# A change to a kernel

A Trainium2 kernel in Tile. Each change is traced through the code before it is run; then its result is given, and at the end why.

## The inputs

From the reference program:

~~~python
D_MODEL = 1024
BATCH = 1
SEQ = 256
DEPTH = 2
NSA_HEADS = 8
NSA_KV_GROUPS = 2
NSA_HPG = NSA_HEADS // NSA_KV_GROUPS
NSA_HEAD_DIM = 64
NSA_WIDTH = NSA_HEADS * NSA_HEAD_DIM
NSA_KV_WIDTH = NSA_KV_GROUPS * NSA_HEAD_DIM
NSA_N_KV = 6
CMP_BLOCK = 32
CMP_STRIDE = 16
SEL_BLOCK = 64
SEL_TOP_N = 16
WINDOW = 512
NSA_QBLOCK = 64
POOL_WINDOWS = (2, 4, 8, 16)
POOL_GROUPS = len(POOL_WINDOWS)
POOL_WIDTH = D_MODEL - NSA_WIDTH
POOL_GROUP_DIM = POOL_WIDTH // POOL_GROUPS
A_IN = NSA_WIDTH + NSA_N_KV * NSA_KV_WIDTH + 3 * NSA_HEADS + POOL_WIDTH
GLA_HEADS = 4
GLA_KEY_WIDTH = D_MODEL // 2
GLA_VAL_WIDTH = D_MODEL
GLA_DK = GLA_KEY_WIDTH // GLA_HEADS
GLA_DV = GLA_VAL_WIDTH // GLA_HEADS
GLA_GATE_RANK = 16
GLA_TAU = 16.0
GLA_CHUNK = 64
C_IN = 2 * GLA_KEY_WIDTH + 2 * GLA_VAL_WIDTH + GLA_GATE_RANK
D_FF = 4 * D_MODEL
N_EVEN = (DEPTH + 1) // 2
N_ODD = DEPTH // 2
ALPHA = (2 * DEPTH) ** 0.25
BETA = (8 * DEPTH) ** -0.25
LN_EPS = 1e-5
MASK_VALUE = -1e30
DEPTH_2 = 1
def setup_inputs(seed=0):
    out = dict(first_inputs(seed))
    for name, value in second_inputs(seed + 1).items():
        if name != "x":
            out[name + "_2"] = value
    return out
def setup_inputs(seed=0):
    import zlib
    import numpy as np
    out = dict(_drawn_inputs(seed))
    spreads = {}
    factors = {'a_cmp_pos': 8.0,
     'a_cmp_b1': 21.903,
     'c_gate_b': 5.487,
     'dn_norm_g_2': 2.846,
     'sgu_ln_g_2': 6.026,
     'sgu_ln_b_2': 37.303,
     'spatial_b_2': 2.9,
     'router_group_b_2': 6.204,
     'router_expert_b_2': 32.968,
     'ln2_b_2': 2.858}
    for name, (base, spread) in spreads.items():
        noise = np.random.default_rng([zlib.crc32(name.encode()), seed]).standard_normal(out[name].shape)
        drawn = base * np.exp(spread * noise) if base else spread * noise
        out[name] = __import__('jax').numpy.asarray(drawn.astype(out[name].dtype))
    for name, factor in factors.items():
        out[name] = (out[name] * factor).astype(out[name].dtype)
    return out
~~~

## The kernel

This version passes the check below. Parts that the changes do not touch are left out, as marked.

~~~python
import math
from contextlib import ExitStack
import concourse.bass as bass
import concourse.tile as tile
from concourse import mybir
from concourse._compat import with_exitstack
F32 = mybir.dt.float32
F16 = mybir.dt.float16
I32 = mybir.dt.int32
AF = mybir.ActivationFunctionType
OP = mybir.AluOpType
AX = mybir.AxisListType
WS = 256.0
IWS = 1.0 / WS
# ... lines 15 to 19 left out
class Plan:
# ... lines 21 to 26 left out
    TICK, BUSY = 10240 / 3, 1280.0
    TABLES = {AF.Exp: (0,), AF.Tanh: (0, 10), AF.Gelu: (10,), AF.Ln: (5,)}
    LOAD = 1283.0
    TURN = 105.0
# ... lines 31 to 38 left out
    def __init__(self, nc):
# ... lines 40 to 43 left out
        self.slots = {}
# ... lines 45 to 52 left out
        self.wait, self.margin, self.patient = 100.0, 50, ("DVE",)
# ... lines 54 to 58 left out
        self.keep, self.calm, self.leak, self.cap = None, 100.0, 0.55, 350.0
        self.began = {}
        self.took = {}
        self.PE = self._Engine(self, "PE", nc.tensor)
# ... lines 63 to 66 left out
    def tile(self, shape, name, dtype, tag, slots, psum=False, lead=None):
        handle = (bass.PSumTensorHandle if psum else bass.SBTensorHandle)(f"{name}_v{len(self.tile_tag)}", list(shape), dtype)
        size = mybir.dt.size(dtype)
        for d in shape[1:]:
            size *= d
        if slots is None:
            self.units[handle.name] = next(k for k in (1, 2, 4) if size <= 1024 * k)
            slots = 0
        slots = tuple(range(slots)) if isinstance(slots, int) else tuple(slots)
        n0, _, b0 = self.caps.get(tag, (0, psum, 0))
        self.caps[tag] = (max(n0, max(slots, default=-1) + 1), psum, max(b0, -(-size // 4) * 4))
        self.tile_tag[handle.name] = tag
        self.slots[handle.name] = slots
# ... lines 80 to 82 left out
    def branch(self, flag, bound, body):
        self.flags.append((flag, bound))
        self.segment += 1
        body()
        self.segment += 1
    def _place(self, ap):
# ... lines 89 to 91 left out
        at = self.slot[ap.tensor.name]
        base = self.phys["H", at // 4][:, 256 * (at % 4):] if tag == "H" else self.phys[tag, at]
        if ap.dtype != F32:
            base = base.bitcast(ap.dtype)
        pitch, old = base.ap[0][0], ap.ap[0][0]
        return bass.AP(tensor=base.tensor, offset=base.offset + ap.offset // old * pitch + ap.offset % old,
                       ap=[[pitch, ap.ap[0][1]]] + [list(d) for d in ap.ap[1:]])
    @staticmethod
    def _region(ap):
        t = ap.tensor
        pitch = ap.ap[0][0]
        size = mybir.dt.size(ap.dtype)
# ... lines 104 to 110 stand in the diff
    @staticmethod
    def _free(ap):
        n = 1
        for d in ap.shape[1:]:
            n *= d
        return n
    @staticmethod
    def _run(ap, first):
        n = 1
        for step, count in reversed([d for d in ap.ap[first:] if d[1] > 1]):
            if step != n:
                break
            n *= count
        return n * mybir.dt.size(ap.dtype)
    def _cost(self, eng, method, out, ins, kwargs):
        n = self._free(out)
        if eng == "PE":
            mv = ins[1] if method == "matmul" else ins[0]
            n = self._free(mv) if method == "matmul" else mv.shape[0]
            if mv.dtype == F32:
                if method == "transpose":
                    return 0.85 * n, 0
                return (1.705 * n if n >= 128 else 216.0 if self._free(ins[0]) > 64 else 109.0), 1.667 * n * ins[0].shape[0] / 128
            if method == "transpose":
                return max(27.0, 2.5 + 0.4167 * n), 0
            return max(27.0, 2.5 + 0.4167 * n), 0.4167 * n * ins[0].shape[0] / 128
        psum = any(self._is_psum(a) for a in ins)
        if eng == "ACT":
            return (52.0 if psum else 95.0) + (185.0 if "accum_out" in kwargs else 0.0) + 0.833 * n, 0
        if ins:
            n = max(n, self._free(ins[0]))
        if eng == "DVE":
            fast = method in ("tensor_copy", "tensor_scalar", "memset") and not psum
            col = any(isinstance(kwargs.get(k), bass.AP) for k in ("scalar", "scalar1")) or (
                method == "tensor_scalar" and any(self._free(a) == 1 for a in ins[1:]))
# ... lines 146 to 150 left out
        run = min(self._run(out, 1), self._run(ins[0], 0))
        return 60.0, max(0.4375 * out.nbytes() / run, out.nbytes() / (360.0 if run >= 512 else 180.0))
    def add(self, eng, method, fn, args, kwargs):
        aps = [a for a in args if isinstance(a, bass.AP)]
        named = {k: v for k, v in kwargs.items() if isinstance(v, bass.AP)}
        if "out" in named:
            outs = [named.pop("out")]
        else:
            outs = [aps.pop(0)]
        if "accum_out" in named:
            outs.append(named.pop("accum_out"))
        order = ("lhsT", "in_", "in0", "data0", "rhs", "in1", "identity")
        ins = aps + [named[k] for k in order if k in named] + [v for k, v in named.items() if k not in order]
        me = len(self.ops)
        dur, xfer = self._cost(eng, method, outs[0], ins, kwargs)
        preds, firsts = {}, []
        acc = [(a, False) for a in ins] + [(a, True) for a in outs]
        for ap, wr in acc:
# ... lines 169 to 197 stand in the diff
                         eng == "PE" and ins[0].dtype == F32, table, self.urgent, mode))
    def order(self):
        import heapq
        import numpy as np
        ops = self.ops
        n = len(ops)
        left = [len(o[6]) for o in ops]
        succ = [[] for _ in range(n)]
        uses, queue, born = {}, {}, {}
        for i, o in enumerate(ops):
# ... lines 208 to 211 left out
            for t in o[7]:
                born[t] = i
                for b in self.slots[t] if self.caps[self.tile_tag[t]][1] else (0,):
# ... lines 215 to 240 left out
        size = [0] * (self.segment + 1)
        for o in ops:
            size[o[10]] += 1
        seg, done_to = 0, size[0]
        now = bw = self.makespan = start = 0.0
        array, loaded = 15, None
        fast, at, seen = False, 0, 0.0
        issued, warm, prior = 0, 0, -1
        shape, self.turns, since_other = (128, 128), 0, 1e18
        since = level = last = 0.0
        pe_left = [sum(1 for o in ops if o[0] == "PE" and o[10] == g) for g in range(self.segment + 1)]
# ... lines 252 to 256 left out
        def first(key, t):
# ... lines 258 to 265 left out
        def fit(t):
# ... lines 267 to 304 left out
            half = [u for u in spots if k == 1 and (m >> (u & 2)) & 3 != 3]
            return 4 * best + (half or spots)[0]
        new_at = {}
        def take(i):
            new, taken = {}, []
            for t in ops[i][8]:
                if t not in slot:
                    at = fit(t)
# ... lines 313 to 331 left out
        def clock():
            nonlocal fast, at, seen
            tick = int(now // self.TICK)
            if tick != at:
                fast, at, seen = tick == at + 1 and seen >= self.BUSY, tick, 0.0
        def flow(work):
            nonlocal level, last
            level = min(level - self.leak * (now - last), self.cap) + work
            last = now
# ... lines 341 to 343 left out
        while issued < n:
# ... lines 345 to 354 left out
            while moved:
                moved = False
                for e in ready:
# ... lines 358 to 373 left out
                    if e == "PE" and pick is None and prior >= 0 and ops[prior + 1:prior + 2]:
                        twin = (ops[prior + 1][9], prior + 1)
                        if ops[prior + 1][0] == "PE" and not ops[prior + 1][11] & array and twin in ready[e] and take(twin[1]):
# ... lines 377 to 394 left out
                    while pick is None and ready[e] and len(skipped) < 48:
# ... lines 396 to 399 left out
                        if e == "ACT" and ops[top[1]][13] and loaded not in ops[top[1]][13]:
                            late = late or top
                            skipped.append(top)
                            continue
# ... lines 404 to 415 left out
                    if pick is None:
                        continue
# ... lines 418 to 420 left out
                        dur += self.LOAD
                    if e == "PE":
                        c = ops[pick][11]
                        prior = pick
                        clock()
                        turn = self.TURN if ops[pick][15] != shape else 0.0
                        if turn:
# ... lines 428 to 434 stand in the diff
                        else:
                            array |= c
                            dur = 56.0 if ops[pick][12] else 27.0
                        if not fast:
                            dur *= 2
                        dur += turn
                    self.began[pick] = now
# ... lines 442 to 461 left out
            if self.keep and busy["PE"] <= now and pe_left[seg] and seg % 2 == 0 and any(x[1] < 2 for x in events):
# ... lines 463 to 466 left out
                elif level < 0 and free["P"] and self.began.get(self.keep[1], 1e9) + 500 < now:
# ... lines 468 to 474 left out
                    array = 15
# ... lines 476 to 480 left out
            if not events:
                if issued == done_to:
                    continue
                stuck = [(e, [(i, sorted(ops[i][8] - slot.keys())) for _, i in sorted(ready[e])[:3]]) for e in ready]
                raise RuntimeError(f"no instruction can go: {stuck}, free {free} {heap}")
            now = events[0][0]
            while events and events[0][0] <= now:
                _, kind, i = heapq.heappop(events)
# ... lines 489 to 512 left out
    def issue(self, tc, sbuf, psum):
        order = self.order()
        self.phys = {}
        for tag, slot in sorted({(self.tile_tag[t], k // 4 if t in self.units else k) for t, k in self.slot.items()}):
            _, ps, size = self.caps[tag]
            self.phys[tag, slot] = (psum if ps else sbuf).tile([128, size // 4], F32, name=f"{tag}_{slot}")
        def emit(seg):
            now = 0
            for i in order:
                if i < 0:
                    if seg == now:
                        ap = self.phys[self.keep[0], 0].bitcast(F16)[:, 0:128]
                        tc.nc.tensor.matmul(self.phys["P", ~i][:, 0:128], ap, ap, start=True, stop=True)
                    continue
                now = self.ops[i][10]
                _, fn, args, kwargs = self.ops[i][:4]
# ... lines 529 to 532 left out
        for b, (flag, bound) in enumerate(self.flags):
            value = tc.nc.values_load(self._place(flag))
            with tc.If(value > bound):
                emit(2 * b + 1)
            emit(2 * b + 2)
@with_exitstack
def block_kernel(ctx: ExitStack, tc: tile.TileContext, I: dict, out: bass.AP, dbg=None, stop=None):
    nc = tc.nc
    plan = Plan(nc)
# ... lines 542 to 547 stand in the diff
    psum = ctx.enter_context(tc.tile_pool(name="psum", bufs=1, space=bass.MemoryType.PSUM))
    def dump(name, ap):
        if dbg is not None and name in dbg:
            SP.dma_start(dbg[name], ap)
    def PS(name, banks, dtype=F32):
        return plan.tile([128, 512 if dtype == F32 else 1024], name, dtype, "P", banks, psum=True)
    def K(shape, name, dtype=F32):
        return plan.tile(shape, name, dtype, "k_" + name, 1)
    def A(shape, name, dtype=F32):
        return plan.tile(shape, name, dtype, "H", None)
    def F(shape, name, dtype=F32):
        return plan.tile(shape, name, dtype, "H", None)
    def B(shape, name, dtype=F32):
        return plan.tile(shape, name, dtype, "H", None)
    def C(shape, name, dtype=F32):
        return plan.tile(shape, name, dtype, "H", None)
    def sm(shape, name, dtype=F32, bufs=2):
        return plan.tile(shape, name, dtype, "s_" + name, bufs)
    def bcast_row(src, n):
        return bass.AP(tensor=src.tensor, offset=src.offset, ap=[[0, 128], [1, n]])
    def h4v(ap, n=4):
        return ap.rearrange("p (h t) -> p h t", h=n)
    def bc_free(col, n):
        return col[:, :, None].to_broadcast([col.shape[0], col.shape[1], n])
    def bc_mid(m, n):
        return m[:, None, :].to_broadcast([m.shape[0], n, m.shape[1]])
    LO, HI = (0, 1, 2, 3), (4, 5, 6, 7)
    R = (slice(0, 64), slice(64, 128))
    plan.reserve = dict(P=1)
    plan.blocks = 47
    plan.line = dict(staged="expert", expert="expert")
    plan.quota = dict(stage=14, split=18, staged=12, expert=28, parts=24)
# ... lines 580 to 588 left out
    def like(ap, dst):
        return by_tile(ap) if len(dst.shape) > len(ap.shape) else ap
    class Unit:
        def __init__(self, kp):
            self.kp, self.parts = kp, []
        def at(self, part, k, cols=slice(None)):
            return self.parts[k // self.kp][part][:, k % self.kp, cols]
    def load_unit(srcs, kt, n, name):
        unit = Unit(max(k for k in (1, 2, 4) if k <= kt and k * n <= 1024))
        for k0 in range(0, kt, unit.kp):
            kp = unit.kp
            st = plan.tile([128, kp, n], name + "_s", F32, "H", None, lead=lead[0])
            for src, c0 in srcs:
                SP.dma_start(st[:, :, c0:c0 + src.shape[1]], src[128 * k0:128 * (k0 + kp)].rearrange("(k p) n -> p k n", p=128))
            hl = plan.tile([128, 2, kp, n], name + "_p", F16, "H", None, lead=lead[1])
            h, l = hl[:, 0], hl[:, 1]
            for k in range(kp):
                for c0 in range(0, n, 512):
                    cs = slice(c0, min(n, c0 + 512))
# ... lines 608 to 623 left out
        S.activation(wh, w, AF.Copy, scale=WS)
        V.scalar_tensor_tensor(out=wl, in0=w, scalar=WS, in1=wh, op0=OP.mult, op1=OP.subtract)
        return Pair(wh, wl)
    def formB(po, us, c0, c1, xt, ts=slice(0, 256)):
# ... lines 628 to 637 left out
    def formA(po, us, c0, c1, xt, i, k0=0, first=True, last=True):
# ... lines 639 to 653 left out
    def chunkB(us, xt, banks, name, halves=False, cols=(0, 128, 256, 384)):
# ... lines 655 to 661 left out
        else:
            for m in range(2):
                p = PS(name, banks)
                for mm in range(2):
                    c0 = cols[2 * m + mm]
# ... lines 667 to 675 left out
        V.tensor_tensor(ol, ps, oh, op=OP.subtract)
# ... lines 677 to 683 left out
    def load_gb(g, b, alloc=None):
        alloc = alloc or A
        gt, bt = alloc([128, 1024], "lng"), alloc([128, 1024], "lnb")
# ... lines 687 to 691 left out
    def norm_stats(y, eps):
        st, mv, rs = sm([128, 2, 6], "bns"), sm([128, 2], "bnm"), sm([128, 2], "bnr")
# ... lines 694 to 700 left out
        cs = slice(512 * c, 512 * (c + 1))
        V.scalar_tensor_tensor(out=x[:, cs], in0=y[:, cs], scalar=mean, in1=gb[0][:, cs], op0=OP.subtract, op1=OP.mult)
        V.scalar_tensor_tensor(out=x[:, cs], in0=x[:, cs], scalar=rs, in1=gb[1][:, cs], op0=OP.mult, op1=OP.add)
    def norm(y, gb, eps, x):
        mean, rs = norm_stats(y, eps)
# ... lines 706 to 735 left out
        acc = [None, None]
# ... lines 737 to 777 left out
    ones = K([128, 128], "ones", F16)
    plan.keep = ("k_ones", len(plan.ops))
# ... lines 780 to 788 left out
        G.affine_select(out=m, in_=m, pattern=[[1 if flip else -1, 128]], compare_op=cmp, fill=fill,
                        base=0, channel_multiplier=-1 if flip else 1)
# ... lines 791 to 801 left out
    G.affine_select(out=amask[:, 128:256], in_=amask[:, 128:256], pattern=[[-1, 128]], compare_op=OP.is_ge,
                    fill=NEG, base=0, channel_multiplier=1)
# ... lines 804 to 813 left out
    G.iota(inv, pattern=[[0, 4], [1, 16]], base=1, channel_multiplier=0, allow_small_or_imprecise_dtypes=True)
# ... lines 815 to 817 left out
    ALPHA = 4.0 ** 0.25
    ALPHA2 = 2.0 ** 0.25
    def nsa_layer(x, xt):
# ... lines 821 to 873 left out
        vt, gt = [], []
# ... lines 875 to 998 left out
        U, R = A([128, 4, 256], "U"), A([128, 4, 256], "R")
# ... lines 1000 to 1067 left out
        S.activation(la, la, AF.Exp, scale=-1.0)
        S.activation(la, la, AF.Ln, bias=1.0)
        V.scalar_tensor_tensor(out=la.rearrange("p h t -> p (h t)"), in0=z.rearrange("p h t -> p (h t)"), scalar=0.0,
                               in1=la.rearrange("p h t -> p (h t)"), op0=OP.min, op1=OP.subtract)
# ... lines 1072 to 1078 left out
        S.activation(eb, bc, AF.Exp, scale=1.0 / 16.0)
        S.activation(en, bc, AF.Exp, scale=-1.0 / 16.0)
# ... lines 1081 to 1083 left out
        S.activation(el, el, AF.Exp, scale=1.0 / 16.0)
# ... lines 1085 to 1168 left out
    def mixer(x, xt, then=None):
# ... lines 1170 to 1204 left out
        V.scalar_tensor_tensor(out=g[:, 0], in0=pv[:, :, 0:8], scalar=IWS, in1=bc_mid(al[:, 1], 2), op0=OP.mult, op1=OP.add)
        S.activation(b, pv[:, :, 8:16], AF.Tanh, scale=0.5 * IWS)
        V.tensor_scalar(b, b, 0.5, 0.5, op0=OP.mult, op1=OP.add)
# ... lines 1208 to 1210 left out
        V.scalar_tensor_tensor(out=g[:, 2], in0=g[:, 0], scalar=0.0, in1=g[:, 1], op0=OP.max, op1=OP.add)
        V.scalar_tensor_tensor(out=g[:, 3], in0=g[:, 2], scalar=-1.0, in1=bc_mid(al[:, 0], 2), op0=OP.mult, op1=OP.mult)
# ... lines 1213 to 1433 left out
        gT = new_xt("sgT", alloc=F, tiles=False)
        for c in range(2):
            su = load_k8(win, 4112 + 512 * c, 512, f"su{c}")
            for m in range(2):
                p = PS("psu", FB)
                for mm in range(2):
                    c0 = 128 * (2 * m + mm)
# ... lines 1441 to 1444 left out
                for mm in range(2):
# ... lines 1446 to 1448 left out
                    for i in range(2):
                        po = p[:, 256 * mm + 128 * i:256 * mm + 128 * (i + 1)]
# ... lines 1451 to 1489 left out
    def moe():
        wr = B([128, 8, 20], "wr")
        SP.dma_start(wr[:, :, 0:4], I["router_group_w_2"][0].rearrange("(k p) n -> p k n", p=128))
        SP.dma_start(wr[:, :, 4:20], I["router_expert_w_2"][0].rearrange("(k p) n -> p k n", p=128))
# ... lines 1494 to 1500 left out
        for j in range(2):
            V.tensor_tensor(wgb[:, j], wr, bc_free(gbc[:, j], 20), op=OP.mult)
        one = B([128, 128], "one")
        G.memset(one, 1.0)
        p = PS("pwr", HI)
        wsum = sm([128, 2, 20], "wsum", bufs=1)
        V.tensor_reduce(wsum, wgb.rearrange("p j k n -> p j n k"), axis=AX.X, op=OP.add)
# ... lines 1508 to 1510 left out
        pm, cb, G16 = [], [], []
        mk, xs = [], []
        flag = sm([1, 1], "flag", I32, bufs=1)
        def route(i, y, gb, eps, name):
            p = PS("prt", HI)
            yt = B([128, 8, 128], "yt")
            for b in range(2):
                pt = PS("ptr", ((0, 1), (2, 3))[i])
                for j in range(4):
                    k = 4 * b + j
                    PE.transpose(pt[:, 128 * j:128 * (j + 1)], y[:, 128 * k:128 * (k + 1)], ident)
                S.activation(yt[:, 4 * b:4 * b + 4], h4v(pt), AF.Copy)
                for k in range(4 * b, 4 * b + 4):
                    PE.matmul(p[:, 0:20], yt[:, k], wgb[:, 0, k], start=(k == 0), stop=(k == 7))
            mean, rs = norm_stats(y, eps)
            nrs = sm([128, 1], "nrs")
            V.tensor_scalar(nrs, rs, -1.0, None, op0=OP.mult)
            plan.urgent = i in URGENT
# ... lines 1529 to 1531 left out
            plan.shift = SHIFT if i == 0 else 0
            lg5 = h4v(lg, 5)
            vj, vi = (a.to_broadcast([128, 5, 4, 4]) for a in (lg5[:, :, None, :], lg5[:, :, :, None]))
            cmp, eq, rank = sm([128, 5, 4, 4], "cmp"), sm([128, 5, 4, 4], "ceq"), sm([128, 5, 4], "rank")
            V.tensor_tensor(cmp, vj, vi, op=OP.is_gt)
            V.tensor_tensor(eq, vj, vi, op=OP.is_equal)
            V.tensor_tensor(eq, eq, before[:, None].to_broadcast([128, 5, 4, 4]), op=OP.mult)
            V.tensor_tensor(cmp, cmp, eq, op=OP.add)
            V.tensor_reduce(rank, cmp, axis=AX.X, op=OP.add)
            w = sm([128, 20], "rw")
            gm_, gs, go, ge, wt = w[:, 0:1], w[:, 1:2], w[:, 4:8], w[:, 8:12], w[:, 12:16]
            V.tensor_scalar(go, rank[:, 0], 0.0, None, op0=OP.is_equal)
            m16 = sm([128, 16], "mk", F16)
# ... lines 1545 to 1568 stand in the diff
            for c in range(2):
                cs = slice(512 * c, 512 * (c + 1))
                norm_half(y, mean, rs, gb, x, c)
                S.activation(xh[:, cs], x[:, cs], AF.Copy)
                G.tensor_tensor(xl[:, cs], x[:, cs], xh[:, cs], op=OP.subtract)
            xs.append((xh, xl))
            lge, top, o1, o2 = h4v(lg[:, 4:20]), sm([128, 2, 4], "top"), sm([128, 4, 4], "o1"), sm([128, 4, 4], "o2")
            for r, o in ((0, o1), (1, o2)):
                V.tensor_scalar(o, rank[:, 1:5], float(r), None, op0=OP.is_equal)
                oh = sm([128, 4, 4], "oh")
                V.tensor_tensor(oh, lge, o, op=OP.mult)
                V.tensor_reduce(top[:, r], oh, axis=AX.X, op=OP.add)
            V.tensor_reduce(gm_, lg[:, 0:4], axis=AX.X, op=OP.max)
# ... lines 1582 to 1590 left out
            V.tensor_tensor(o1, o1, bc_free(ge, 4), op=OP.mult)
            V.tensor_tensor(o2, o2, bc_free(wt, 4), op=OP.mult)
            c = sm([128, 16], "cb")
            V.tensor_tensor(h4v(c), o1, o2, op=OP.add)
            ch, cl = sm([128, 16], "cbh", F16), sm([128, 16], "cbl", F16)
            V.tensor_copy(ch, c)
            V.tensor_tensor(cl, c, ch, op=OP.subtract)
            cb.append((c, ch, cl))
            plan.shift = 0
            return x
        return route, lambda x: experts(x, xs, pm, cb, G16, flag)
# ... lines 1602 to 1607 stand in the diff
            banks = (0, 1, 5, 6, 7) if a == 0 else (5, 6, 7)
            for dh in range(4):
                xd = A([128, 2, 2, 128 * np_], "xg", F16) if f16 else A([128, 2, 128 * np_], "xg")
                for dt in range(2):
# ... lines 1612 to 1621 stand in the diff
                            V.tensor_copy(dst, p)
# ... lines 1623 to 1644 stand in the diff
            for n in range(2):
                S.activation(hl[:, 0, n], t[:, n], AF.Copy, scale=WS)
                V.scalar_tensor_tensor(out=hl[:, 1, n], in0=t[:, n], scalar=WS, in1=hl[:, 0, n], op0=OP.mult, op1=OP.subtract)
            return hl
        def load_up(q, f16):
            gu = {}
            for k0 in range(0, 8, 2):
                for e in range(2):
                    t = plan.tile([128, 2, 512], "gu", F32, "H", None, lead="staged" if f16 else "expert")
# ... lines 1654 to 1657 left out
                    if f16:
                        hl = split(t, "guh")
                        ts = [hl[:, 0], hl[:, 1]]
                    for k in range(2):
                        gu[k0 + k, e] = [a[:, :, 256 * k:256 * (k + 1)] for a in ts]
            return gu
        def load_down(q):
            du = {}
            for c in range(2):
                for e in range(2):
                    t = plan.tile([128, 2, 512], "ed", F32, "H", None, lead="staged" if q in DOWN16 else "expert")
                    SP.dma_start(t, wd[2 * q + e, :, 512 * c:512 * (c + 1)].rearrange("(f p) n -> p f n", p=128))
                    if q in DOWN16:
                        t = split(t, "edh")
                    for f in range(2):
                        du[c, f, e] = (t[:, 0, f], t[:, 1, f]) if q in DOWN16 else (t[:, f],)
            return du
        def products(po, lhs, rhs, first, last):
            pairs = [(0, 0), (0, 1), (1, 0)][:3 if len(lhs[0]) == 2 else 1]
            for n, (a, b) in enumerate(pairs):
                for e in range(2):
                    PE.matmul(like(po[half[e]], rhs[e][b]), lhs[e][a], rhs[e][b], start=(first and n == 0), stop=(last and n == len(pairs) - 1),
                              skip_group_check=True)
        for q in range(8):
            qa, qb, up16 = next(g for g in GROUPS if q < g[1])
            if q == qa:
                xg, gT, cws = gather(qa, qb, up16)
            if q == 0:
                acc = [[PS("acc", ((0, 1), (2, 3))[i]) for c in range(2)] for i in range(2)]
            q4, f16 = q - qa, up16
            gu = load_up(q, up16)
            pg = PS("peg", (4, 5))
            for k in range(8):
                lhs = []
                for e in range(2):
                    cs = slice(64 * (2 * q4 + e), 64 * (2 * q4 + e + 1))
                    xd = xg[k // 2]
                    lhs.append((xd[:, 0, k % 2, cs], xd[:, 1, k % 2, cs]) if f16 else (xd[:, k % 2, cs],))
                products(pg, lhs, [gu[k, e] for e in range(2)], k == 0, k == 7)
            t1 = C([128, 256], "t1")
            S.activation(t1, pg[:, 0:256], AF.Tanh, scale=0.5 * IWS if f16 else 0.5)
            V.scalar_tensor_tensor(out=t1, in0=t1, scalar=1.0, in1=pg[:, 0:256], op0=OP.add, op1=OP.mult)
            V.scalar_tensor_tensor(out=t1, in0=t1, scalar=cws[:, q4:q4 + 1], in1=pg[:, 256:512], op0=OP.mult, op1=OP.mult)
            du = load_down(q)
            plan.shift = LATER if q == 6 else 0
            f16 = q in DOWN16
            p = PS("peh", (6, 7))
            for f in range(2):
                PE.transpose(p[:, 128 * f:128 * (f + 1)], t1[:, 128 * f:128 * (f + 1)], ident)
            pv = h4v(p[:, 0:256], 2)
            if f16:
                hT = C([128, 2, 2, 128], "hT", F16)
                split_ps(pv, hT[:, 0], hT[:, 1])
            else:
# ... lines 1712 to 1717 stand in the diff
                    lhs = [(hT[:, 0, f, half[e]], hT[:, 1, f, half[e]]) if f16 else (hT[:, f, half[e]],) for e in range(2)]
                    products(py, lhs, [du[c, f, e] for e in range(2)], f == 0, f == 1)
# ... lines 1720 to 1729 stand in the diff
        def rest():
            xt = new_xt("x5U")
            for i in range(2):
# ... lines 1733 to 1739 stand in the diff
            sel = [A([16, 8, 128], "sel") for _ in range(2)]
            for q in range(2):
                G.memset(sel[q], 1.0)
                G.affine_select(out=sel[q], in_=sel[q], pattern=[[-1, 8], [0, 128]], compare_op=OP.is_equal, fill=0.0,
                                base=-8 * q, channel_multiplier=1)
            acc2 = [[PS("acc2", ((0, 1), (2, 3))[i]) for c in range(2)] for i in range(2)]
            for e in range(16):
                gu = [load_unit([(wg[e, 512 * u:512 * (u + 1), :], 0)], 4, 256, f"eg{u}") for u in range(2)]
                uu = [load_unit([(wu[e, 512 * u:512 * (u + 1), :], 0)], 4, 256, f"eu{u}") for u in range(2)]
                du = load_unit([(wd[e], 0)], 2, 1024, "ed")
# ... lines 1750 to 1752 left out
                S.activation(cbt, pc[:, 0:256], AF.Copy, scale=0.5 * IWS * IWS)
                pg, pu = PS("peg", HI), PS("peu", HI)
                h = Pair(B([128, 2, 256], "eh", F16), B([128, 2, 256], "el", F16))
                for po, wt in ((pg, gu), (pu, uu)):
                    for f in range(2):
                        formB(po[:, 256 * f:256 * (f + 1)], wt, 128 * f, 128 * (f + 1), xt)
                t1 = B([128, 2, 256], "t1")
                S.activation(t1, h4v(pg, 2), AF.Tanh, scale=0.5 * IWS)
                V.scalar_tensor_tensor(out=t1, in0=t1, scalar=1.0, in1=h4v(pg, 2), op0=OP.add, op1=OP.mult)
                V.tensor_tensor(t1, t1, h4v(pu, 2), op=OP.mult)
                V.tensor_tensor(t1, t1, bc_mid(cbt, 2), op=OP.mult)
                S.activation(h.h, t1, AF.Copy)
                V.tensor_tensor(h.l, t1, h.h, op=OP.subtract)
                for i in range(2):
                    ts = slice(128 * i, 128 * (i + 1))
                    for c in range(2):
                        cs = slice(512 * c, 512 * (c + 1))
                        for k in range(2):
                            PE.matmul(acc2[i][c], h.h[:, k, ts], du.at(0, k, cs), start=(e == 0 and k == 0), stop=False)
                            PE.matmul(acc2[i][c], h.h[:, k, ts], du.at(1, k, cs), start=False, stop=False)
                            PE.matmul(acc2[i][c], h.l[:, k, ts], du.at(0, k, cs), start=False, stop=(e == 15 and k == 1))
            for i in range(2):
                for c in range(2):
                    cs = slice(512 * c, 512 * (c + 1))
                    V.scalar_tensor_tensor(out=y[i][:, cs], in0=acc2[i][c], scalar=IWS / ALPHA2, in1=y[i][:, cs],
                                           op0=OP.mult, op1=OP.add)
            finish()
        def finish():
            for i in range(2):
                xo = A([128, 1024], "xo")
                norm(y[i], gb, EPS / (ALPHA2 * ALPHA2), xo)
                for c in range(2):
# ... lines 1785 to 1791 stand in the diff
        m_gt = tri("m_gt", OP.is_gt, chunk=True, dtype=F16)
        m_full = tri("m_full", OP.is_ge, flip=True, dtype=F16)
        msel = K([128, 2, 128], "msel", F16)
        G.memset(msel, 0.0)
        G.memset(msel[0:64, 0], 1.0)
        G.memset(msel[64:128, 1], 1.0)
        ones1 = K([1, 128], "ones1", F16)
# ... lines 1799 to 1806 stand in the diff
                        channel_multiplier=0)
        c_gt, c_incl = K([128, 64], "c_gt", F16), K([128, 64], "c_incl", F16)
        c_inclf, c_id = K([128, 64], "c_inclf"), K([128, 64], "c_id")
        for r in R:
            for dst, src in ((c_gt, m_gt), (c_incl, m_incl), (c_inclf, m_incl), (c_id, ident)):
                G.tensor_copy(dst[r], src[r, r])
        ip, ifr = K([128, 1], "ip", I32), B([128, 64], "ifr", I32)
        G.iota(ip, pattern=[[0, 1]], base=0, channel_multiplier=1)
        G.iota(ifr, pattern=[[1, 64]], base=0, channel_multiplier=0)
        V.tensor_scalar(ip, ip, 63, None, op0=OP.bitwise_and)
        lev, lev1t = K([128, 6, 64], "lev", F16), K([128, 64], "lev1t", F16)
# ... lines 1818 to 1828 left out
        V.tensor_tensor(lev, ff, bc_free(pf[:, :, 0], 64), op=OP.is_equal)
# ... lines 1830 to 1834 left out
        V.tensor_scalar(lev1t, ff[:, 0], pf[:, 1, 1:2], None, op0=OP.is_equal)
    m_incl = m_gt = m_full = msel = c_gt = c_incl = c_inclf = c_id = lev = lev1t = ones1 = before = identh = slot1 = None
    def run():
        xs, xts = nsa_layer(x, xt)
        for i in range(2):
            dump(f"x1_{i}", xs[i])
        if stop == "nsa":
            return
        xs, xts = mlp(I["mlp_w1"][0], I["mlp_w2"][0], xs, xts, ALPHA, I["ln2_g"][0], I["ln2_b"][0], "x2")
        for i in range(2):
            dump(f"x2_{i}", xs[i])
# ... lines 1846 to 1848 left out
        xs, xts = gla_layer(xs, xts)
        for i in range(2):
            dump(f"x3_{i}", xs[i])
        if stop == "gla":
            return
        xs, xts = mlp(I["mlp_w1"][1], I["mlp_w2"][1], xs, xts, ALPHA, I["ln2_g"][1], I["ln2_b"][1], "x4")
        for i in range(2):
            dump(f"x4_{i}", xs[i])
# ... lines 1857 to 1859 left out
        xs, xts = mixer(xs, xts, route)
        for i in range(2):
            dump(f"x5_{i}", xs[i])
# ... lines 1863 to 1875 left out
def kernel(**inputs):
# ... lines 1877 to 1883 left out
    for name in _INS:
        a = _np.ascontiguousarray(inputs[name])
        arrays[f"in_{name}_dram"] = a
        args[name] = nc.dram_tensor(f"in_{name}_dram", a.shape, _mybir.dt.from_np(a.dtype), kind="ExternalInput").ap()
# ... lines 1888 to 1892 left out
~~~

## The check

Each version is built for the chip and then run in the instruction-level simulator with its race detector on. The run must end, and the outputs must be finite and agree with the reference within bounds. A version can fail by a data race, a semaphore race, a deadlock, NaN or inf, wrong values, a read of memory that it has not written, or a refusal by the build. The simulator fills memory that was never written with NaN and refuses most reads of bytes that still belong to an earlier tile. Tile gives a tile its slot at its first write; tiles of one tag take their slots in the order in which the code first writes them, while other ready work may be reordered; a deadlock over slots is found when the kernel is built.

## Change 1, to the kernel above

~~~diff
--- before.py
+++ after.py
@@ -104,7 +104,12 @@
         p0 = ap.offset // pitch
         lo = ap.offset % pitch
         hi = lo + sum((n - 1) * s for s, n in ap.ap[1:]) + 1
-        return t.name, p0, p0 + ap.ap[0][1], lo * size, hi * size
+        period = None
+        if len(ap.ap) == 3 and ap.ap[2][0] == 1 and ap.ap[2][1] < ap.ap[1][0]:
+            step, run = ap.ap[1][0], ap.ap[2][1]
+            if lo % step + run <= step:
+                period = (step * size, lo % step * size, (lo % step + run) * size)
+        return t.name, p0, p0 + ap.ap[0][1], lo * size, hi * size, period
     def _is_psum(self, ap):
         tag = self.tile_tag.get(ap.tensor.name)
         return tag is not None and self.caps[tag][1]
@@ -169,29 +174,33 @@
             name = ap.tensor.name
             if name not in self.tile_tag:
                 continue
-            _, p0, p1, lo, hi = self._region(ap)
+            _, p0, p1, lo, hi, period = self._region(ap)
             if self.caps[self.tile_tag[name]][1]:
-                p0, p1, lo, hi = 0, 128, 0, 2048
+                p0, p1, lo, hi, period = 0, 128, 0, 2048, None
             h = self.hist.get(name)
             if h is None:
                 h = self.hist[name] = []
                 firsts.append(name)
             keep = []
             for e in h:
-                op, w, a0, a1, b0, b1 = e
+                op, w, a0, a1, b0, b1, ph = e
+                if period and ph and period[0] == ph[0] and (period[2] <= ph[1] or ph[2] <= period[1]):
+                    keep.append(e)
+                    continue
                 hit = op != me and (wr or w) and p0 < a1 and a0 < p1 and lo < b1 and b0 < hi
                 if hit:
                     preds[op] = preds.get(op, False) or (w and not wr)
-                if hit and wr and p0 <= a0 and a1 <= p1 and lo <= b0 and b1 <= hi:
+                if hit and wr and p0 <= a0 and a1 <= p1 and lo <= b0 and b1 <= hi and (not period or ph and period[0] == ph[0] and period[1] <= ph[1] and ph[2] <= period[2]):
                     continue
                 keep.append(e)
-            keep.append((me, wr, p0, p1, lo, hi))
+            keep.append((me, wr, p0, p1, lo, hi, period))
             self.hist[name] = keep
         cols, mode = 0, None
         if eng == "PE":
             mode = tuple(next(k for k in (32, 64, 128) if n <= k) for n in (ins[0].shape[0], self._free(ins[0])))
-            p0 = outs[0].offset // outs[0].ap[0][0]
-            cols = sum(1 << b for b in range(p0 // 32, -(-(p0 + outs[0].ap[0][1]) // 32)))
+            at = ins[0] if mode == (32, 128) else outs[0]
+            p0 = at.offset // at.ap[0][0]
+            cols = sum(1 << b for b in range(p0 // 32, -(-(p0 + at.ap[0][1]) // 32)))
         tiles = {ap.tensor.name for ap, _ in acc if ap.tensor.name in self.tile_tag}
         table = next((self.TABLES[a] for a in args if not isinstance(a, bass.AP) and a in self.TABLES), None) if eng == "ACT" else None
         self.ops.append((eng, fn, args, kwargs, dur, xfer, preds, firsts, tiles, me + self.shift, self.segment, cols,
@@ -428,7 +437,7 @@
                             since_other = 1e18
                         shape = ops[pick][15]
                         self.turns += turn > 0
-                        if c & array:
+                        if turn or c & array:
                             array = c
                             seen += ops[pick][5]
                             flow(ops[pick][5])
@@ -542,6 +551,7 @@
     V, S, G, PE, SP = plan.DVE, plan.ACT, plan.POOL, plan.PE, plan.SP
     GROUPS, DOWN16 = ((0, 4, True), (4, 8, True)), range(2)
     SHIFT = 120
+    SLOTS = 32
     LATER = 0
     URGENT = (1,)
     sbuf = ctx.enter_context(tc.tile_pool(name="sbuf", bufs=1))
@@ -1545,24 +1555,22 @@
             V.scalar_tensor_tensor(out=h4v(m16), in0=rank[:, 1:5], scalar=1.5, in1=bc_free(go, 4), op0=OP.is_lt, op1=OP.mult)
             mk.append(m16)
             p = PS("ppos", HI)
-            PE.matmul(p[:, 0:16], m_full, m16, start=True, stop=(i == 0))
-            if i == 1:
-                PE.matmul(p[:, 0:16], ones, mk[0], start=False, stop=True)
+            PE.matmul(p[:, 0:16], m_full, m16, start=True, stop=True)
             if i == 1:
                 pcnt = PS("pcnt", HI)
                 for j in range(2):
-                    PE.matmul(pcnt[0:1, 0:16], ones[:, 0:1], mk[j], start=(j == 0), stop=(j == 1))
+                    PE.matmul(pcnt[0:1, 16 * j:16 * (j + 1)], ones[:, 0:1], mk[j], start=True, stop=True)
                 cnt = sm([1, 1], "cnt", bufs=1)
-                V.tensor_reduce(cnt, pcnt[0:1, 0:16], axis=AX.X, op=OP.max)
+                V.tensor_reduce(cnt, pcnt[0:1, 0:32], axis=AX.X, op=OP.max)
                 V.tensor_copy(flag, cnt)
             pos = sm([128, 16], "pos")
             V.tensor_tensor(pos, p[:, 0:16], m16, op=OP.mult)
             pm.append(pos)
-            gt = B([128, 16, 64], "gt", F16)
+            if i == 0:
+                G16.append(B([128, 16, 2, SLOTS], "gt", F16))
             for hf in range(2):
                 es = slice(8 * hf, 8 * hf + 8)
-                V.tensor_tensor(gt[:, es], bc_mid(slot1, 8), bc_free(pos[:, es], 64), op=OP.is_equal)
-            G16.append(gt)
+                V.tensor_tensor(G16[0][:, es, i], bc_mid(slot1, 8), bc_free(pos[:, es], SLOTS), op=OP.is_equal)
             plan.urgent = False
             x = A([128, 1024], name)
             xh, xl = B([128, 1024], "xsh", F16), B([128, 1024], "xsl", F16)
@@ -1602,6 +1610,9 @@
     def experts(x, xs, pm, cb, G16, flag):
         wg, wu, wd = I["expert_w_gate_2"][0], I["expert_w_up_2"][0], I["expert_w_down_2"][0]
         half = (slice(0, 64), slice(64, 128))
+        fourth = [slice(32 * r, 32 * (r + 1)) for r in range(4)]
+        def slots(q, n=1):
+            return G16[0][:, 2 * q:2 * (q + n)].rearrange("p e i s -> p (e i s)")
         def gather(a, b, f16):
             np_ = b - a
             xg = []
@@ -1612,10 +1623,10 @@
                     d = 2 * dh + dt
                     ps = [PS("pgx", banks)[:, 0:128 * np_] for _ in range(2 if f16 else 1)]
                     for i in range(2):
-                        g = G16[i][:, 2 * a:2 * b].rearrange("p e s -> p (e s)")
                         for pt in range(2):
-                            PE.matmul(ps[pt if f16 else 0], xs[i][pt][:, 128 * d:128 * (d + 1)], g,
-                                      start=(i == 0 if f16 else i + pt == 0), stop=(i == 1 if f16 else i + pt == 2))
+                            o = ps[pt if f16 else 0].rearrange("p (e i s) -> p e i s", i=2, s=SLOTS)[:, :, i]
+                            PE.matmul(o, xs[i][pt][:, 128 * d:128 * (d + 1)], G16[0][:, 2 * a:2 * b, i],
+                                      start=(f16 or pt == 0), stop=(f16 or pt == 1))
                     for pt, p in enumerate(ps):
                         dst = xd[:, pt, dt] if f16 else xd[:, dt]
                         if (pt if f16 else dt):
@@ -1623,22 +1634,22 @@
                         else:
                             S.activation(dst, p, AF.Copy)
                 xg.append(xd)
-            gT = B([128, np_, 256], "gT", F16)
+            gT = B([128, np_, 128], "gT", F16)
             pw = PS("pcw", (6, 7))
             p = PS("pgt", (6, 7), F16)
             for n in range(np_):
-                q = a + n
+                gq = slots(a + n)
+                PE.transpose(p[:, 128 * n:128 * (n + 1)], gq, identh)
                 for i in range(2):
-                    gq = G16[i][:, 2 * q:2 * q + 2].rearrange("p e s -> p (e s)")
-                    PE.transpose(p[:, 256 * n + 128 * i:256 * n + 128 * (i + 1)], gq, identh)
                     for r in (1, 2):
-                        PE.matmul(pw[:, 16 * n:16 * n + 16], gq, cb[i][r], start=(i == 0 and r == 1), stop=(i == 1 and r == 2))
-            V.tensor_copy(gT, p[:, 0:256 * np_].rearrange("p (q t) -> p q t", q=np_))
+                        PE.matmul(pw[:, 32 * n + 16 * i:32 * n + 16 * i + 16], gq, cb[i][r], start=(r == 1), stop=(r == 2))
+            V.tensor_copy(gT, p[:, 0:128 * np_].rearrange("p (q t) -> p q t", q=np_))
             cws = sm([128, 4], "cws")
             for e in range(2):
-                rs = half[e]
-                V.tensor_scalar(cws[rs, 0:np_], pw[rs, 2 * a + e:2 * a + e + 18 * np_ - 17:18],
-                                8.0 * IWS * IWS if f16 else 8.0, None, op0=OP.mult)
+                for i in range(2):
+                    rs, c0 = fourth[2 * e + i], 16 * i + 2 * a + e
+                    V.tensor_scalar(cws[rs, 0:np_], pw[rs, c0:c0 + 34 * np_ - 33:34],
+                                    8.0 * IWS * IWS if f16 else 8.0, None, op0=OP.mult)
             return xg, gT, cws
         def split(t, name):
             hl = plan.tile([128, 2, 2, 512], name, F16, "H", None, lead="parts")
@@ -1712,6 +1723,7 @@
                 hT = C([128, 2, 128], "hT")
                 S.activation(hT, pv, AF.Copy)
             scale = IWS if f16 else 1.0
+            yc = []
             for c in range(2):
                 py = PS("pey", (6, 7))
                 for f in range(2):
@@ -1720,10 +1732,14 @@
                 ys = C([128, 2, 512], "ys", F16)
                 S.activation(ys[:, 0], py, AF.Copy, scale=scale)
                 V.scalar_tensor_tensor(out=ys[:, 1], in0=py, scalar=scale, in1=ys[:, 0], op0=OP.mult, op1=OP.subtract)
-                for i in range(2):
-                    for pt in range(2):
-                        PE.matmul(acc[i][c], gT[:, q4, 128 * i:128 * (i + 1)], ys[:, pt], start=(q == 0 and pt == 0),
-                                  stop=(q == 7 and pt == 1))
+                yc.append(ys)
+            for pt in range(2):
+                for c in range(2):
+                    for e in range(2):
+                        for i in range(2):
+                            rs = fourth[2 * e + i]
+                            PE.matmul(acc[i][c ^ e], gT[rs, q4], yc[c ^ e][rs, pt], start=(q == 0 and pt == 0 and c == 0),
+                                      stop=(q == 7 and pt == 1 and c == 1), skip_group_check=True)
         plan.shift = 0
         gb = load_gb(I["ln2_g_2"][0], I["ln2_b_2"][0], F)
         y = [resid(acc[i], x[i], 1.0 / (16.0 * ALPHA2)) for i in range(2)]
@@ -1733,7 +1749,7 @@
                 to_xt(xt, i, x[i])
             combT = B([16, 256], "combT")
             for i in range(2):
-                V.scalar_tensor_tensor(out=cb[i][0], in0=pm[i], scalar=64.5, in1=cb[i][0], op0=OP.is_gt, op1=OP.mult)
+                V.scalar_tensor_tensor(out=cb[i][0], in0=pm[i], scalar=SLOTS + 0.5, in1=cb[i][0], op0=OP.is_gt, op1=OP.mult)
                 p = PS("pcb", HI)
                 PE.transpose(p[0:16, 0:128], cb[i][0], ident)
                 V.tensor_copy(combT[:, 128 * i:128 * (i + 1)], p[0:16, 0:128])
@@ -1785,7 +1801,7 @@
                     cs = slice(512 * c, 512 * (c + 1))
                     SP.dma_start(out[0, 128 * i:128 * (i + 1), cs], xo[:, cs])
         finish()
-        plan.branch(flag, 64, rest)
+        plan.branch(flag, SLOTS, rest)
     def constants():
         nonlocal m_incl, m_gt, m_full, msel, c_gt, c_incl, c_inclf, c_id, lev, lev1t, ones1, before, identh, slot1
         m_incl = tri("m_incl", OP.is_ge, flip=True, chunk=True, dtype=F16)
@@ -1799,8 +1815,8 @@
         G.memset(ones1, 1.0)
         identh = K([128, 128], "identh", F16)
         G.tensor_copy(identh, ident)
-        slot1 = K([128, 64], "slot1", F16)
-        G.iota(slot1, pattern=[[1, 64]], base=1, channel_multiplier=0, allow_small_or_imprecise_dtypes=True)
+        slot1 = K([128, SLOTS], "slot1", F16)
+        G.iota(slot1, pattern=[[1, SLOTS]], base=1, channel_multiplier=0, allow_small_or_imprecise_dtypes=True)
         before = K([128, 4, 4], "before")
         G.memset(before, 1.0)
         G.affine_select(out=before, in_=before, pattern=[[1, 4], [-1, 4]], compare_op=OP.is_gt, fill=0.0, base=0,
~~~

### Trace

1. The hunks in order.
- `_region`: returns `period` for 3-dim strided patterns.
- `add`: skips history entries of equal period with disjoint runs; PSUM gets `period = None`; `cols` comes from `ins[0]` in mode (32, 128).
- `order`: `turn or c & array`.
- `SLOTS = 32`.
- `route`: `ppos` per token tile, `pcnt[0:1, 0:32]`, one tile `G16[0]` [128, 16, 2, 32] F16.
- `fourth`, `slots`.
- `gather`: strided output `o` in `pgx`; `gT` [128, 4, 128]; `pw` 32 columns per n; `cws` written by quarters.
- Down projection: `yc` list; 32-row matmuls into `acc[i][c ^ e]`.
- `rest` threshold, `plan.branch(flag, SLOTS, rest)`, `slot1` [128, 32].

2. `period`: can it drop a needed edge? Equal step and disjoint runs modulo the step mean disjoint bytes in one tile. Example: `G16[0][:, es, i]` has step 64 elements, run 32, giving (128, 0, 64) for i=0 and (128, 64, 128) for i=1. These share no byte. The pruning line drops an old entry under a strided write only when its run lies inside the new run. PSUM is forced to whole-tile overlap, so its accesses keep code order. Both edits are sound.

3. Writes of `G16[0]`. route(0) writes [:, 0:8, 0] and [:, 8:16, 0]; route(1) writes the same with i=1. All 16×2×32 elements are written before `gather` reads. `slot1` holds 1..32 and `pos` is the inclusive count in the token tile, 0 for an unrouted token, so each slot selects at most one token. The tile is 2048 bytes per partition and replaces two tiles of 2048 bytes.

4. Overflow. `pcnt` columns 0:16 and 16:32 are each written by one `start=True, stop=True` matmul; the second clears bits, not data, and the reduce reads exactly 0:32. `flag > 32` runs `rest`, where `pm[i] > 32.5` keeps exactly the tokens without a slot. Bound, threshold and iota agree.

5. The gather matmuls. Both entries of `GROUPS` have f16 True, np_=4. `ps[pt]` is 512 fp32 columns, viewed as e=8, i=2, s=32. For i=0 the output is columns 0:32, 64:96, …, 448:480; for i=1 it is 32:64, …, 480:512. The moving operand `G16[0][:, 2a:2b, i]` is [128, 8, 32], the same shape. `start=(f16 or pt == 0)` and `stop` are both True, so each matmul is its own group. Does the i=1 start damage the i=0 columns? The Trainium skill, "PSUM — Partial Sum Buffer", states that a first matmul clears the written-bits of its bank and quadrants and leaves the data. Nothing accumulates afterwards, and all 512 columns are written before the copy into `xd`. `cs = 64 * (2 * q4 + e)` then picks expert 2q4+e with i=0 slots first, matching `fourth[2 * e + i]`.

6. `gT`. `slots(a + n)` is [128, 128], contiguous, ordered (e i s). The transposes fill `p[:, 0:512]` F16 and the copy reads 0:512. Row 64e+32i+s, column t is the selector of token t of tile i. This is the stationary operand needed for `acc[i]`.

7. `pw` and `cws`. Groups run r=1, r=2 back to back at columns 32n+16i, up to 128, so no start falls inside another group. For row quarter (e, i) the wanted column is 32n+16i+2(a+n)+e = c0+34n. With a=0, e=0, i=0: 0:103:34 gives 0, 34, 68, 102. With a=4, e=1, i=1: c0=25, 25:128:34 gives 25, 59, 93, 127, inside the written range. Quarters start at partitions 0, 32, 64, 96 for both input and output; all 128 rows of `cws[:, 0:4]` are written.

8. The scatter loop, q=0, pt=0. Trip c=0 issues:
- e=0, i=0: `acc[0][0]`, rows 0:32, start.
- e=0, i=1: `acc[1][0]`, rows 32:64, start.
- e=1, i=0: `acc[0][1]`, rows 64:96, start.
- e=1, i=1: `acc[1][1]`, rows 96:128, start.
Trip c=1 issues `acc[0][1]` rows 0:32, `acc[1][1]` rows 32:64, `acc[0][0]` rows 64:96, `acc[1][0]` rows 96:128. Each accumulator gets exactly one start, on its first write, and one stop at q=7, pt=1, c=1. Each `acc[i][c']` sums both experts' quarters of `yc[c']` for both pt. The arithmetic is right, and lhsT and rhs start on the same partition.

9. Do different row tiles write one bank unordered? The four accumulators sit in four banks of 0..3, and within one trip of c the four row tiles use four different banks. Across trips the bank changes row tile. `acc[0][0]` is written from row tile 0 (c=0, first matmul), then from row tile 64 (c=1, seventh matmul). `acc[0][1]` is written from row tile 64 (third), then from row tile 0 (fifth), two instructions later. All outputs are 512 columns on 128 partitions, the same bank and quadrants. The Trainium skill, "PSUM — Partial Sum Buffer", quotes that different row tiles cannot access one bank at the same time and that software must synchronise them; it reports error 1004 for such writes.

10. What orders the third and fifth matmul? The printed code has no wait, no other engine's instruction and no drain between them; both read `gT` and `yc`, already complete, and `skip_group_check=True` concerns groups only. The Trainium skill, "TensorE: Matmul & The Clock Gate", states that matmuls start and end in program order, but that matmuls on different row groups run concurrently, about 4 ns apart. Program order therefore does not separate their write streams. The fourth matmul (row tile 96) and the fifth (row tile 0) need different row groups, so only the first matmul's use of row tile 0 holds the fifth back. The third starts later than the first and ends later, so its 512-column stream can still be writing when the fifth begins. Tile gives two TensorE writes to one tile queue order only, and the plan's edge fixes issue order only. The removed loop used full 128-row matmuls, which had no such pair. The hazard recurs three times per q on each of eight q. How the detector treats this pair is not in the printed lines.

11. Slots and space. Two `ys` tiles (2048 bytes each) are now live together, while `gT` falls from 2048 to 1024 bytes and `G16` by 2048 bytes. `pey` takes banks 6 or 7, each freed by the `ys` writes, which no longer wait on the scatter. The `fit` and `take` lines are left out. No slot cycle shows in the printed code.

12. Weighing. Indices, first writes, start flags and operand legality close in steps 2 to 8, so wrong values, NaN and unwritten reads are not expected. A build refusal of the strided PSUM output or of row tile 96 is not supported by any printed line. What stays open is step 10: within one q of the printed scatter loop, each `acc` bank is written from two row tiles with nothing beyond queue order. The `c ^ e` rotation spaces these writes but does not synchronise them. The forecast is a PSUM bank conflict reported as a data race at q=0 of the scatter; a pass is the next most likely outcome.

Verdict before the run: it fails with a data race (chance of passing: 36 in 100).

### Result

The version failed with a data race.

~~~text
PsumBankConflict: PSUM bank conflict (core 0): PE WRITE(P_1_111) and the earlier PE WRITE(P_1_111) both use PSUM bank 1, partitions 0-31, and nothing orders them: the earlier instruction is PE instruction #13418 and engine PE is only synchronized with PE instructions through #13396. PSUM collision: two Tensor Engine matmuls from different row tiles (stationary operands at SBUF partitions 0 and 64, tiling mode 32x128) write the same PSUM bank quadrant (partitions 0-127 and 0-127) without ordering. The PE array runs different row tiles of one tiling mode concurrently; on trn2 this is NRT error 1004 (PSUM_COLLISION) at 4 or more fp32 columns per matmul and silently wrong sums at 1-2 columns.
Prior Instruction I-10450 :  PE Matmult wait:S[Activation_49]>=963 out=[dt.float32@P_1_111_set:[[512, 128], [1, 512]]] in=[dt.float16@H_36_99_set:[[2048, 32], [1, 512]], dt.float16@H_17_80_set+1024:[[2048, 32], [1, 128]]] start_tensor_calc=True stop_tensor_calc=False tile_size=(32, 128) tile_position=(0, 0) ldweights=False 
Current Instruction I-10455 :  PE Matmult out=[dt.float32@P_1_111_set:[[512, 128], [1, 512]]] in=[dt.float16@H_36_99_set+131072:[[2048, 32], [1, 512]], dt.float16@H_17_80_set+132096:[[2048, 32], [1, 128]]] start_tensor_calc=False stop_tensor_calc=False tile_size=(32, 128) tile_position=(64, 0) ldweights=False 
~~~

## Trying a fix

Steps 9 and 10 found it. The message's PE WRITE pair on P_1_111 is `acc[0][0]`, written with start from row tile 0 and later from row tile 64, PE #13418, synchronized only through #13396. Each accumulator must keep one row tile: rows ordered (i, e, s) give tile i 64 contiguous rows.

~~~diff
--- before.py
+++ after.py
@@ -1635,4 +1635,8 @@
                             S.activation(dst, p, AF.Copy)
                 xg.append(xd)
+            gp = B([128, np_, 128], "gp", F16)
+            gpv = gp.rearrange("p n (i e s) -> p n i e s", i=2, e=2)
+            for i in range(2):
+                V.tensor_copy(gpv[:, :, i], G16[0][:, 2 * a:2 * b, i].rearrange("p (n e) s -> p n e s", e=2))
             gT = B([128, np_, 128], "gT", F16)
             pw = PS("pcw", (6, 7))
@@ -1640,5 +1644,5 @@
             for n in range(np_):
                 gq = slots(a + n)
-                PE.transpose(p[:, 128 * n:128 * (n + 1)], gq, identh)
+                PE.transpose(p[:, 128 * n:128 * (n + 1)], gp[:, n], identh)
                 for i in range(2):
                     for r in (1, 2):
@@ -1684,9 +1688,9 @@
                         du[c, f, e] = (t[:, 0, f], t[:, 1, f]) if q in DOWN16 else (t[:, f],)
             return du
-        def products(po, lhs, rhs, first, last):
+        def products(po, lhs, rhs, first, last, rows=half):
             pairs = [(0, 0), (0, 1), (1, 0)][:3 if len(lhs[0]) == 2 else 1]
             for n, (a, b) in enumerate(pairs):
-                for e in range(2):
-                    PE.matmul(like(po[half[e]], rhs[e][b]), lhs[e][a], rhs[e][b], start=(first and n == 0), stop=(last and n == len(pairs) - 1),
+                for e, rs in enumerate(rows):
+                    PE.matmul(like(po[rs], rhs[e][b]), lhs[e][a], rhs[e][b], start=(first and n == 0), stop=(last and n == len(pairs) - 1),
                               skip_group_check=True)
         for q in range(8):
@@ -1728,6 +1732,7 @@
                 py = PS("pey", (6, 7))
                 for f in range(2):
-                    lhs = [(hT[:, 0, f, half[e]], hT[:, 1, f, half[e]]) if f16 else (hT[:, f, half[e]],) for e in range(2)]
-                    products(py, lhs, [du[c, f, e] for e in range(2)], f == 0, f == 1)
+                    srcs = [fourth[2 * e + i] for i in range(2) for e in range(2)]
+                    lhs = [(hT[:, 0, f, s], hT[:, 1, f, s]) if f16 else (hT[:, f, s],) for s in srcs]
+                    products(py, lhs, [du[c, f, e] for i in range(2) for e in range(2)], f == 0, f == 1, fourth)
                 ys = C([128, 2, 512], "ys", F16)
                 S.activation(ys[:, 0], py, AF.Copy, scale=scale)
@@ -1736,9 +1741,8 @@
             for pt in range(2):
                 for c in range(2):
-                    for e in range(2):
-                        for i in range(2):
-                            rs = fourth[2 * e + i]
-                            PE.matmul(acc[i][c ^ e], gT[rs, q4], yc[c ^ e][rs, pt], start=(q == 0 and pt == 0 and c == 0),
-                                      stop=(q == 7 and pt == 1 and c == 1), skip_group_check=True)
+                    for i in range(2):
+                        rs = half[i]
+                        PE.matmul(acc[i][c], gT[rs, q4], yc[c][rs, pt], start=(q == 0 and pt == 0),
+                                  stop=(q == 7 and pt == 1), skip_group_check=True)
         plan.shift = 0
         gb = load_gb(I["ln2_g_2"][0], I["ln2_b_2"][0], F)
~~~

Every write of `acc[i][c]` now comes from row tile 64*i, so no bank sees two row tiles, and both experts are summed in one contraction. The down products write four 32-partition column tiles of `py`, disjoint quadrants with their own starts. New risks are acceptance of those column tiles, the four-dimensional copy, and the extra 1024-byte `gp`, which `gT` and `G16` savings should cover. A pass is likely. Chance of passing: 80 in 100.

The patched version passed the check.

The pass shows that the build and the detector accept the patched version, its column tiles of `py` and its extra `gp` included (not run on a chip). It cures the fault: each accumulator keeps one row tile. It gives up 32-row scatter tiles and the `c ^ e` rotation; `cols` still takes `ins[0]` only in mode (32, 128). In the cause, #13418 is misassigned: "the earlier instruction is PE instruction #13418", thus the row tile 0 write. "Must keep one row tile" is too strict: a wait for the earlier write's completion at each change of row tile would also order the writes.

## Why change 1 failed

The deciding rule is in the message and on the page cited in step 9: different row tiles must not write one bank at once, and software must synchronise them. Queue order does not. The original loop used full 128-row matmuls, so it had one row tile. The fault is one that a trn2 chip would meet: both sources give error 1004 for overlapping writes of 4 or more columns, and these have 512 (not run).

The trace in hindsight. Step 9 decided it, with the rule and the bank that the message fits.

Step 10 followed the other pair, `acc[0][1]` (64, then 0): the same fault, but not the one reported. Its "three times per q" holds per bank, twelve over four banks. Its claim about what holds the fifth matmul back was an inference, and its positions are code order, which `Plan.order` may change. Step 11 rested on left-out `fit` and `take` lines. Its "no longer wait on the scatter" is false as a statement about data: in the removed loop, too, the `ys` writes read only `py` and their own tile, never the scatter's result. In step 2, "its accesses keep code order" holds for PSUM pairs with at least one write; `wr or w` gives two reads no edge.

The failing run settles that the detector flags such pairs and that the build accepted the slots, the strided PSUM output and row tile 96. It checked no values. The patched version's pass bears out the values of the parts that it kept, among them the strided gather, `cws` and the `period` edits, but it no longer has the 32-row scatter.

To carry over. When matmuls contract over 32- or 64-row slices, list for each PSUM bank the start partitions of the stationary operands that write it. Two different starts of one tiling mode on one bank and quadrant need something that makes the later write wait for the earlier one's completion, such as a semaphore, or a layout that gives the bank one row tile; spacing them in the queue is not synchronisation.
